# A change to a kernel

A Trainium2 kernel in raw Bass. Each change is traced through the code before it is run; then its result is given, and at the end why.

## The inputs

From the reference program:

~~~python
D_MODEL = 1024
BATCH = 1
SEQ = 1024
DEPTH = 1
DEC_BATCH = 8
DEC_SEQ = 8
PAST_LEN = 4096
PAGE_SIZE = 128
ATT_HEADS = 8
N_KV_HEADS = 2
HEAD_DIM = 64
ATT_WIDTH = ATT_HEADS * HEAD_DIM
ROPE_THETA = 500000.0
IDX_HEADS = 8
IDX_DIM = 64
TOPK_MAX = 256
Q_BLOCK = 128
GDN_HEADS = 4
GDN_DK = 128
GDN_DV = 128
GDN_WIDTH = GDN_HEADS * GDN_DV
GDN_CONV_DIM = 2 * GDN_HEADS * GDN_DK + GDN_WIDTH
CONV_K = 4
GDN_CHUNK = 64
MIX_WIDTH = ATT_WIDTH + GDN_WIDTH
D_FF = 2816
LN_EPS = 1e-5
NORM_EPS = 1e-6
DEEP_ALPHA = (2 * DEPTH) ** 0.25
DEEP_BETA = (8 * DEPTH) ** -0.25
SPLITS = (ATT_WIDTH, N_KV_HEADS * HEAD_DIM, N_KV_HEADS * HEAD_DIM, IDX_HEADS * IDX_DIM, IDX_DIM, IDX_HEADS,
          GDN_CONV_DIM, GDN_WIDTH, GDN_HEADS, GDN_HEADS)
IN_WIDTH = sum(SPLITS)
SPLIT_POINTS = tuple(int(s) for s in np.cumsum(SPLITS)[:-1])
kernel_name = 'dsa_gdn_macaron_deepnorm_step'
~~~

The reference program's inputs, by name, type and shape:

~~~text
x_prompt: float32 [1, 1024, 1024]
x_sample: float32 [8, 8, 1024]
cache_k: float32 [1, 320, 128, 2, 64]
cache_v: float32 [1, 320, 128, 2, 64]
cache_kidx: float32 [1, 320, 128, 64]
state_gdn: float32 [1, 8, 4, 128, 128]
state_conv: float32 [1, 8, 3, 1536]
page_table: int32 [8, 32]
ffn1_w_gate: float32 [1, 1024, 2816]
ffn1_w_up: float32 [1, 1024, 2816]
ffn1_w_down: float32 [1, 2816, 1024]
ln1_g: float32 [1, 1024]
ln1_b: float32 [1, 1024]
w_in: float32 [1, 1024, 3408]
conv_w: float32 [1, 4, 1536]
a_log: float32 [1, 4]
dt_bias: float32 [1, 4]
gdn_norm_w: float32 [1, 128]
w_o: float32 [1, 1024, 1024]
ln2_g: float32 [1, 1024]
ln2_b: float32 [1, 1024]
ffn2_w_gate: float32 [1, 1024, 2816]
ffn2_w_up: float32 [1, 1024, 2816]
ffn2_w_down: float32 [1, 2816, 1024]
ln3_g: float32 [1, 1024]
ln3_b: float32 [1, 1024]
~~~

## The kernel

This version passes the check below. Parts that the changes do not touch are left out, as marked.

~~~python
from contextlib import ExitStack
import numpy as np
import concourse.bass as bass
from concourse import mybir
F32 = mybir.dt.float32
F32R = mybir.dt.float32r
BF16 = mybir.dt.bfloat16
I32 = mybir.dt.int32
ALU = mybir.AluOpType
ACT = mybir.ActivationFunctionType
AX = mybir.AxisListType
P = 128
D = 1024
KT = D // P
PROMPT = 1024
DEC_B, DEC_T = 8, 8
SAMPLE = DEC_B * DEC_T
NT = PROMPT + SAMPLE
SLICES = 3
SL = 364
USED = (SL, SL, NT - 2 * SL)
TP = SLICES * SL
TILES = 9
D_FF = 2816
FB = D_FF // P
CHUNKS = FB // 2
ALPHA = 2.0 ** 0.25
LN_EPS = 1e-5
NORM_EPS = 1e-6
def tile_width(t):
    return P if t < PROMPT // P else SAMPLE
def slices(t):
    return [slice(s * SL, (s + 1) * SL) for s in range(t)]
class Scope:
    def __init__(self, nc, ctx, name, side="left"):
        self.nc, self.ctx, self.name, self.side = nc, ctx, name, side
    def sb(self, name, shape, dt=F32):
        return self.ctx.enter_context(self.nc.sbuf_tensor(f"{self.name}_{name}", shape, dt, side=self.side))
    def ps(self, name, shape, dt=F32):
        return self.ctx.enter_context(self.nc.psum_tensor(f"{self.name}_{name}", shape, dt))
    def sem(self, name):
        return self.nc.alloc_semaphore(f"{self.name}_{name}")
class Named(dict):
    def __init__(self, sc):
        super().__init__()
        self.sc = sc
    def __missing__(self, name):
        self[name] = self.sc.sem(name)
        return self[name]
def three_pass(pe, out, w_hi, w_lo, x_hi, x_lo, ks, start=True, stop=True):
    last = None
# ... lines 52 to 57 left out
def load_tokens(nc, x_prompt, x_sample, ident, res, x_hi, x_lo, raws, w_gate, w_up):
    with ExitStack() as ctx:
        sc = Scope(nc, ctx, "load")
        rows = sc.sb("rows", [P, 2, D])
        turned = sc.ps("turned", [P, 2, KT, P])
        rows_in = [sc.sem("rows_in0"), sc.sem("rows_in1")]
        turned_done, hi_done, lo_done, res_done, pads = (sc.sem(n) for n in (
            "turned_done", "hi_done", "lo_done", "res_done", "pads"))
        block = ctx.enter_context(nc.Block())
        @block.sync
        def _(sp):
            for t in range(TILES):
                w = tile_width(t)
                src = x_prompt[0, t * P:(t + 1) * P, :] if t < TILES - 1 else x_sample.rearrange("b t d -> (b t) d")
                if t >= 2:
                    sp.wait_ge(turned_done, t - 1)
                sp.dma_start(rows[0:w, t % 2, :], src).then_inc(rows_in[t % 2], 16)
        @block.gpsimd
        def _(pool):
            load_first(pool, raws, w_gate, w_up, sc.sem("first_in"))
        @block.tensor
        def _(pe):
            for t in range(TILES):
                w = tile_width(t)
                pe.wait_ge(rows_in[t % 2], 16 * (t // 2 + 1))
# ... lines 83 to 88 left out
                last.then_inc(turned_done, 1)
        @block.scalar
        def _(act):
            for t in range(TILES):
                w, c = tile_width(t), t * P
                act.wait_ge(turned_done, t + 1)
                act.activation(x_hi[:, :, c:c + w], turned[:, t % 2, :, 0:w], ACT.Copy).then_inc(hi_done, 1)
        @block.vector
        def _(dve):
            for buf in (x_hi, x_lo, res):
                dve.memset(buf[:, :, NT:TP].bitcast(F32) if buf is not res else buf[:, :, NT:TP], 0.0)
            for t in range(TILES):
                w, c = tile_width(t), t * P
                dve.wait_ge(hi_done, t + 1)
                dve.tensor_scalar(res[:, :, c:c + w], turned[:, t % 2, :, 0:w], ALPHA, None,
                                  ALU.mult).then_inc(res_done, 1)
                dve.tensor_tensor(x_lo[:, :, c:c + w], turned[:, t % 2, :, 0:w],
                                  x_hi[:, :, c:c + w].bitcast(F32), ALU.subtract).then_inc(lo_done, 1)
def first_weights(sc, name):
    return {k: sc.sb(f"{name}_raw_{k}", [P, 1024]) for k in "gu"}
def load_first(eng, raws, w_gate, w_up, sem):
    for kind, w in (("g", w_gate), ("u", w_up)):
# ... lines 111 to 119 stand in the diff
        lo = {k: sc.sb(f"lo_{k}", [P, 1024], F32R) for k in "gu"}
        d_hi = sc.sb("hi_d", [P, 2, 1024], F32R)
        d_lo = sc.sb("lo_d", [P, 2, 1024], F32R)
        act_buf = sc.sb("hidden", [P, 2, TP])
        h_hi = sc.sb("h_hi", [P, 2, 2, TP], F32R)
# ... lines 125 to 130 stand in the diff
        gate_filled, up_filled, down_filled = (sc.sem(n) for n in ("gate_filled", "up_filled", "down_filled"))
        silu_done, mul_done, hhi_done, hlo_done, added_a, added_b = (sc.sem(n) for n in (
            "silu_done", "mul_done", "hhi_done", "hlo_done", "added_a", "added_b"))
        filled = {"g": gate_filled, "u": up_filled}
        block = ctx.enter_context(nc.Block())
        def weight_block(w, n):
            return w[0, :, bass.ts(n, P)].rearrange("(k p) f -> p k f", p=P)
        def load(eng, kind, n, first):
            if not first:
                eng.wait_ge(wlo_done[kind], n)
            if kind == "d":
                src = w_down[0, bass.ts(n, P), :]
                dst = raw["d"][:, :]
            else:
                src = weight_block(w_gate if kind == "g" else w_up, n)
                dst = raw[kind][:, :].rearrange("p (k f) -> p k f", k=KT)
            eng.dma_start(dst, src).then_inc(raw_in[kind], 16)
        @block.sync
        def _(sp):
            with sp.Fori(1, FB) as n:
                load(sp, "g", n, False)
                load(sp, "u", n, False)
# ... lines 153 to 158 stand in the diff
            with pool.Fori(1, FB - 2) as n:
                load(pool, "d", n, False)
        @block.tensor
        def _(pe):
            def gates(g, par, first=False):
                for fb in range(2):
                    n = g * 2 + fb
                    pe.wait_ge(wlo_done["g"], n + 1)
                    if fb == 1 or not first:
                        pe.wait_ge(silu_done, n)
                    if fb == 0 and not first:
                        pe.wait_ge(added_a, g * 4 - 4)
                    three_pass(pe, ps_a, lambda k: hi["g"][:, k * P:(k + 1) * P],
                               lambda k: lo["g"][:, k * P:(k + 1) * P],
                               lambda k: x_hi[:, k], lambda k: x_lo[:, k], range(KT)).then_inc(gate_filled, 1)
                    pe.wait_ge(wlo_done["u"], n + 1)
                    if fb == 1 or not first:
                        pe.wait_ge(mul_done, n)
                    if fb == 0 and not first:
                        pe.wait_ge(added_b, g * 4 - 4)
# ... lines 179 to 184 stand in the diff
                    pe.wait_ge(wlo_done["u"], FB + 1)
                else:
                    pe.wait_ge(wlo_done["d"], d * 2 + 2)
                pe.wait_ge(hlo_done, d * 2 + 2)
                if last:
                    pe.wait_ge(added_a, d * 4)
                    pe.wait_ge(added_b, d * 4)
                for m in range(8):
# ... lines 193 to 196 left out
                    else:
                        pe.wait_ge(added_a if m % 2 == 0 else added_b, d * 4 + m // 2)
# ... lines 199 to 204 left out
            gates(0, 0, first=True)
            with pe.Fori(0, CHUNKS // 2) as i:
                gates(i * 2 + 1, 1)
                down(i * 2, 0)
# ... lines 209 to 216 stand in the diff
                gates(i * 2 + 2, 0, False, False)
                down(i * 2 + 1, False)
            gates(CHUNKS - 2, 1, False, False)
            down(CHUNKS - 3, False)
            gates(CHUNKS - 1, 0, False, True)
            down(CHUNKS - 2, False, True)
            down(CHUNKS - 1, True)
        @block.scalar
        def _(act):
            def weight_hi(kind, n, first=False):
                if not first:
                    act.wait_ge(raw_in[kind], n * 16)
                    act.wait_ge(filled[kind], n)
# ... lines 230 to 239 stand in the diff
                    act.wait_ge(gate_filled, n + 1)
                    if not first:
                        act.wait_ge(hlo_done, n - 1)
                    act.activation(act_buf[:, fb, :].rearrange("p (s c) -> p s c", s=SLICES), ps_a[:, :, 0:SL],
                                   ACT.Silu).then_inc(silu_done, 1)
                    if not (last and fb == 1):
                        weight_hi("g", n + 1)
                    act.wait_ge(mul_done, n + 1)
                    if not first:
                        act.wait_ge(down_filled, g * 8 - 8)
                    act.activation(h_hi[:, par, fb, :], act_buf[:, fb, :], ACT.Copy).then_inc(hhi_done, 1)
                    if not (last and fb == 1):
# ... lines 252 to 281 stand in the diff
                    if not (last and fb == 1):
                        weight_lo("g", n + 1)
                    dve.wait_ge(silu_done, n + 1)
                    dve.wait_ge(up_filled, n + 1)
                    hid = act_buf[:, fb, :].rearrange("p (s c) -> p s c", s=SLICES)
                    dve.tensor_tensor(hid, hid, ps_b[:, :, 0:SL], ALU.mult).then_inc(mul_done, 1)
                    dve.wait_ge(hhi_done, n + 1)
                    dve.tensor_tensor(h_lo[:, par, fb, :], act_buf[:, fb, :], h_hi[:, par, fb, :].bitcast(F32),
# ... lines 290 to 316 stand in the diff
def norm(nc, name, g, b, ident, ones_mean, res, x_hi, x_lo, resid_out=None, early=None, store=None):
    with ExitStack() as ctx:
        sc = Scope(nc, ctx, name)
        gb = sc.sb("gb", [P, 2, KT])
        sq = sc.sb("sq", [P, 2, KT, SL])
        eps = sc.sb("eps", [P, 1])
        table = sc.sb("table", [P, 1])
        rstd = sc.sb("rstd", [P, SLICES, SL])
        mean = sc.ps("mean", [P, SLICES, 512])
        var = sc.ps("var", [P, 2, 512])
        if store is not None:
            turned = sc.ps("turned", [P, 3, 4, P])
            rows = sc.sb("rows", [P, 3, D])
        s = Named(sc)
        block = ctx.enter_context(nc.Block())
        cols = slices(SLICES)
        last_slice = [((t + 1) * P - 1 if t < TILES - 1 else NT - 1) // SL for t in range(TILES)]
        @block.sync
        def _(sp):
            column_load(sp, gb[:, 0, :], g[0], s["gb_in"])
            column_load(sp, gb[:, 1, :], b[0], s["gb_in"])
            if resid_out is not None:
                for i in range(SLICES):
                    for h in range(2):
                        sp.wait_ge(s["made"], KT * i + 4 * h + 4)
                        sp.dma_start(resid_out[4 * h:4 * h + 4, :, cols[i]].rearrange("k p c -> p k c"),
                                     res[:, 4 * h:4 * h + 4, cols[i]]).then_inc(s["res_out"], 16)
                sp.wait_ge(s["res_out"], 32 * SLICES)
            if early is not None:
                early(sp, s["early_in"])
            if store is not None:
                y_prompt, y_sample = store
                for t in range(TILES):
                    w = tile_width(t)
                    dst = (y_prompt[0, t * P:(t + 1) * P, :] if t < TILES - 1
                           else y_sample.rearrange("b t d -> (b t) d"))
                    sp.wait_ge(s["copied"], 2 * t + 2)
                    sp.dma_start(dst, rows[0:w, t % 3, :]).then_inc(s[f"out_done{t % 3}"], 16)
# ... lines 355 to 357 left out
        def _(pe):
# ... lines 359 to 363 left out
            def variances(i):
                pe.wait_ge(s["squared"], i + 1)
                if i >= 2:
                    pe.wait_ge(s["std_done"], i - 1)
                for k in range(KT):
                    last = pe.matmul(var[:, i % 2, 0:SL], ones_mean[:, :], sq[:, i % 2, k, :],
                                     start=k == 0, stop=k == KT - 1)
                last.then_inc(s["var_done"], 1)
# ... lines 372 to 395 left out
        def _(act):
# ... lines 397 to 405 left out
            def shift(i, h):
                act.wait_ge(s["squared"], i + 1)
                act.wait_ge(s["scaled"], 2 * i + h + 1)
                for k in range(4 * h, 4 * h + 4):
                    act.activation(res[:, k, cols[i]], res[:, k, cols[i]], ACT.Identity, scale=gb[:, 0, k:k + 1],
                                   bias=gb[:, 1, k:k + 1]).then_inc(s["made"], 1)
                if x_hi is not None:
                    act.wait_ge(s["made"], KT * i + 4 * h + 4)
                    act.activation(x_hi[:, 4 * h:4 * h + 4, cols[i]], res[:, 4 * h:4 * h + 4, cols[i]], ACT.Copy
                                   ).then_inc(s["hi_done"], 1)
# ... lines 416 to 431 left out
        def _(dve):
            def centre(i):
                dve.wait_ge(s["mean_done"], i + 1)
                dve.tensor_tensor(res[:, :, cols[i]], res[:, :, cols[i]],
                                  mean[:, i, 0:SL].unsqueeze(1).to_broadcast([P, KT, SL]),
                                  ALU.subtract).then_inc(s["centred"], 1)
            def invert(i):
                dve.wait_ge(s["std_done"], i + 1)
                dve.reciprocal(rstd[:, i, :], rstd[:, i, :]).then_inc(s["inverted"], 1)
            def scale(i):
                dve.wait_ge(s["inverted"], i + 1)
                dve.wait_ge(s["squared"], i + 1)
                dve.wait_ge(s["centred"], i + 1)
                for h in range(2):
                    r = res[:, 4 * h:4 * h + 4, cols[i]]
                    dve.tensor_tensor(r, r, rstd[:, i, :].unsqueeze(1).to_broadcast([P, 4, SL]), ALU.mult
                                      ).then_inc(s["scaled"], 1)
            def low(i, h):
                if x_hi is not None:
                    dve.wait_ge(s["hi_done"], 2 * i + h + 1)
                    dve.wait_ge(s["made"], KT * i + 4 * h + 4)
                    x = slice(4 * h, 4 * h + 4)
                    dve.tensor_tensor(x_lo[:, x, cols[i]], res[:, x, cols[i]], x_hi[:, x, cols[i]].bitcast(F32),
                                      ALU.subtract)
            def copy(i):
                for t in range(TILES):
# ... lines 458 to 460 left out
                    for half in range(2):
                        n = 2 * t + half
                        dve.wait_ge(s["turned_done"], n + 1)
                        if t >= 3:
                            dve.wait_ge(s[f"out_done{t % 3}"], 16 * (t // 3))
                        dve.tensor_copy(rows[0:w, t % 3, half * 512:half * 512 + 512].rearrange(
                            "p (k f) -> p k f", k=4), turned[0:w, n % 3, :, :]).then_inc(s["copied"], 1)
            dve.memset(eps[:, :], LN_EPS).then_inc(s["eps_set"], 1)
# ... lines 469 to 476 left out
            scale(1)
            copy(0)
            low(1, 0)
            invert(2)
            scale(2)
            low(1, 1)
            copy(1)
# ... lines 484 to 489 stand in the diff
CONV_K = 4
QKV_BLOCKS = 12
W_Q, W_K, W_V, W_QI, W_KI, W_WI, W_QKV, W_Z, W_BA = 0, 512, 640, 768, 1280, 1344, 1352, 2888, 3400
ROT = HD // 4
# ... lines 494 to 502 left out
def rope_tables():
    half = ROT // 2
# ... lines 505 to 513 left out
def index_work():
# ... lines 515 to 517 left out
    for c, pair in enumerate(pairs):
        for h in range(0, 8, 2):
            for part, head in ((0, h), (1, h + 1), (0, h + 1), (1, h)):
                t, lo, hi = pair[part]
                work.append((2 * c + part, t, head, lo, hi))
    return work
INDEX_FROM, INDEX_TO = 7, 12
SEARCH_BITS = {14: 2, 15: 2, 16: 1, 17: 2, 18: 2, 19: 2, 20: 4, 21: 1, 22: 2, 23: 2, 24: 3, 25: 3, 26: 3, 27: 3}
def spare_slots(n, k):
# ... lines 527 to 532 left out
    if INDEX_FROM <= n < INDEX_TO:
        first = (n - INDEX_FROM) * 16 + 2 * k
# ... lines 535 to 542 left out
def project(nc, w_in, cos_in, sin_in, causal_in, conv_w, state_conv, a_log, dt_bias, ident, ones, x_hi, x_lo,
# ... lines 544 to 548 left out
    before = {}
# ... lines 550 to 553 left out
    with ExitStack() as ctx:
        sc = Scope(nc, ctx, "proj")
        raw = sc.sb("raw", [P, 2, 1024])
# ... lines 557 to 575 left out
        ps = [sc.ps("ps_a", [P, SLICES, 512]), sc.ps("ps_b", [P, SLICES, 512])]
# ... lines 577 to 582 left out
        rows = shared[0:27, TILES * P + TP:TILES * P + TP + QKV_BLOCKS * P]
# ... lines 584 to 587 left out
        block = ctx.enter_context(nc.Block())
        arrived, total, vec_blocks = [], [0, 0], [0]
        for n, (kind, _, parts) in enumerate(plan):
# ... lines 591 to 838 left out
            def weight_lo(n):
                dve.wait_ge(s["whi_done"], n + 1)
                if plan[n][0] == "wba":
                    v = lambda b: b[:, n % 2, :].rearrange("p (k f) -> p k f", k=KT)[:, :, 0:16]
                    dve.tensor_tensor(v(w_lo), v(raw), v(w_hi).bitcast(F32), ALU.subtract).then_inc(s["wlo_done"], 1)
                else:
                    dve.tensor_tensor(w_lo[:, n % 2, :], raw[:, n % 2, :], w_hi[:, n % 2, :].bitcast(F32),
                                      ALU.subtract).then_inc(s["wlo_done"], 1)
# ... lines 847 to 1012 left out
        sc = Scope(nc, ctx, "delta")
        cur = sc.sb("cur", [P, 2, 12, P])
        q_n, m, x, tt, gu, x1, o = (sc.sb(n, [P, 2, GH, P]) for n in ("q_n", "m", "x", "tt", "gu", "x1", "o"))
# ... lines 1016 to 1025 left out
        block = ctx.enter_context(nc.Block())
        @block.sync
        def _(sp):
            for c in range(n_chunks):
                if c >= 2:
                    sp.wait_ge(s["turned"], c - 1)
                sp.dma_start(cur[:, c % 2], qkv_in[:, :, c * P:(c + 1) * P]).then_inc(s[f"staged{c % 2}"], 16)
            sp.wait_ge(s["state_done"], n_chunks)
            sp.dma_start(state_out, state[:, :, :]).then_inc(s["state_stored"], 16)
            sp.wait_ge(s["state_stored"], 16)
        @block.gpsimd
        def _(pool):
            def store(c):
                pool.wait_ge(s["o_done"], c + 1)
                pool.dma_start(o_out[c], o[:, c % 2].rearrange("p h v -> p (h v)")).then_inc(s[f"o_stored{c % 2}"], 16)
            for c in range(n_chunks):
                store(c)
            for g in range(2):
                pool.wait_ge(s[f"o_stored{g}"], 16 * pairs)
# ... lines 1045 to 1393 left out
    cols = slice(PROMPT, NT)
    upper, strict, causal_t, levels = masks
    with ExitStack() as ctx:
        sc = Scope(nc, ctx, "sdelta")
# ... lines 1398 to 1405 left out
        gu, x1, m, pt, x, y, tt = (sc.sb(i, [n, GH, n]) for i in ("gu", "x1", "m", "pt", "x", "y", "tt"))
# ... lines 1407 to 1419 left out
        block = ctx.enter_context(nc.Block())
        state_rows = state[:, :, :, :].rearrange("p b h v -> p (b h) v")
        @block.sync
        def _(sp):
            sp.dma_start(cur[:, :, :], qkv_in[:, :, cols]).then_inc(s["staged"], 16)
            sp.dma_start(state_rows, state_in.rearrange("b h k v -> k (b h) v")).then_inc(s["state_loaded"], 16)
            sp.wait_ge(s["o_done"], 1)
            sp.dma_start(o_out, o[:, :, :].rearrange("p h v -> p (h v)")).then_inc(s["stored"], 16)
            for h in range(GH):
                sp.wait_ge(s["state_added"], h + 1)
                sp.dma_start(state_out[:, h].rearrange("b k v -> k b v"), state[:, :, h, :]).then_inc(s["stored"], 16)
            sp.wait_ge(s["stored"], 16 * (GH + 1))
        @block.gpsimd
        def _(pool):
            for dst, src in later_tables:
                pool.dma_start(dst, src).then_inc(s["later_in"], 16)
# ... lines 1436 to 1554 left out
                dve.tensor_tensor(dst[:, :, :], src[0:n], over_cols(scale, P), ALU.mult).then_inc(s["scaled"], 1)
# ... lines 1556 to 1608 left out
PAGES = 32
# ... lines 1610 to 1630 left out
    _, numbers = nc.values_load_multi_w_load_instructions(pages[0:1, slot:slot + 4], engines=(engine,))
# ... lines 1632 to 1635 left out
    pairs, chunks, bufs = DEC_B // 2, PAGES // 4, 8
# ... lines 1637 to 1642 left out
        sc = Scope(nc, ctx, "ixs")
        raw = sc.sb("raw", [P, bufs, 4, P])
# ... lines 1645 to 1654 left out
        turned = sc.ps("turned", [P, 2, 512])
        dots = sc.ps("dots", [P, 2, 512])
        total = sc.ps("total", [P, 2, 512])
# ... lines 1658 to 1661 left out
        block = ctx.enter_context(nc.Block())
# ... lines 1663 to 1671 left out
        def _(sp):
            for n in range(total_steps):
                load_step(sp, mybir.EngineType.SP, "sp", n)
        @block.gpsimd
        def _(pool):
            for n in range(total_steps):
                load_step(pool, mybir.EngineType.Pool, "pool", n)
# ... lines 1679 to 1805 left out
    cols = []
    for _, w, total, eng in items:
        a = eng == "act"
        cols.append([w - TOPK + 1, 2 * TOPK - 1 - w, 2 if a else 1, -total if a else 0])
    table = np.broadcast_to(np.array(cols, np.float32).T[None], (P, 4, len(cols)))
# ... lines 1811 to 1820 left out
        self.table, self.bits = sc.sb(f"{name}_table", [P, 4, n]), sc.sb(f"{name}_bits", [P, TOP_BITS + n], I32)
        self.found, self.cand, self.hit, self.low, self.high = (
            sc.sb(f"{name}_{i}", [P, n], I32) for i in ("found", "cand", "hit", "low", "high"))
# ... lines 1824 to 1826 left out
        t, w, _, _ = self.items[i]
# ... lines 1828 to 1875 left out
        found, low, high, hit = (x[:, :] for x in (self.found, self.low, self.high, self.hit))
# ... lines 1877 to 1916 left out
        self.parts = sc.sb(f"{name}_parts", [P, 2 * ACT_PARTS])
# ... lines 1918 to 1951 left out
    for k, (n, a, _) in enumerate(slots):
# ... lines 1953 to 1958 left out
        sc = Scope(nc, ctx, "att")
        probs = sc.sb("probs", [P, 2, 2, PROMPT])
        probs_t = sc.sb("probs_t", [P, 2, 2, 8, P])
        peak, low = sc.sb("peak", [P, 4]), sc.sb("low", [P, 4])
# ... lines 1963 to 1971 left out
        turned = sc.ps("turned", [P, 2, 4, P])
# ... lines 1973 to 1975 left out
        block = ctx.enter_context(nc.Block())
# ... lines 1977 to 1979 left out
        def _(sp):
            for i, t in enumerate(order + [TILES - 1]):
                cols = slice(t * P, t * P + tile_width(t))
                sp.dma_start(q[:, :, cols], q_in[:, :, cols].rearrange("j p c -> p j c")).then_inc(s[f"q_in{i}"], 16)
            sp.wait_ge(s[f"q_in{TILES - 1}"], 16)
# ... lines 1985 to 2212 left out
    pairs, chunks, bufs, lag = DEC_B // 2, PAGES // 4, 4, 10
    total = pairs * chunks
    owner = {0: ("sp", "sp", "act", "sp"), 1: ("act", "pool", "pool", "pool")}
    with ExitStack() as ctx:
        sc = Scope(nc, ctx, "ats")
# ... lines 2218 to 2228 left out
        low = sc.sb("low", [P, 2])
        sums = sc.sb("sums", [P, 2, chunks + 1])
        norm = sc.sb("norm", [P, 2])
        out = sc.sb("out", [P, 2, HD])
        turned = sc.ps("turned", [P, 2, 512])
# ... lines 2234 to 2239 left out
        block = ctx.enter_context(nc.Block())
# ... lines 2241 to 2276 left out
        def _(sp):
            for j in range(4):
                sp.dma_start(q[:, j, :], q_in[j, :, PROMPT:NT]).then_inc(s["q_in"], 16)
            load_all(sp, mybir.EngineType.SP, "sp")
        @block.gpsimd
        def _(pool):
            load_all(pool, mybir.EngineType.Pool, "pool")
# ... lines 2284 to 2509 left out
def mixer_output(nc, w_o, res_in, mix_hi, mix_lo, res):
    with ExitStack() as ctx:
        sc = Scope(nc, ctx, "wo")
        raw = sc.sb("raw", [P, 2, 1024])
        w_hi = sc.sb("w_hi", [P, 2, 1024], F32R)
        w_lo = sc.sb("w_lo", [P, 2, 1024], F32R)
        ps = [sc.ps("ps_a", [P, SLICES, 512]), sc.ps("ps_b", [P, SLICES, 512])]
        s = Named(sc)
        block = ctx.enter_context(nc.Block())
# ... lines 2519 to 2531 left out
        def _(pool):
            for par in range(2):
                pool.wait_ge(s[f"raw_in{par}"], 48)
            for m in range(KT):
                pool.dma_start(res[:, m, :], res_in[m]).then_inc(s["res_in"], 16)
# ... lines 2537 to 2566 left out
        def _(dve):
# ... lines 2568 to 2572 left out
            def low(m):
                dve.wait_ge(s["hi_made"], m + 1)
                dve.tensor_tensor(w_lo[:, m % 2, :], raw[:, m % 2, :], w_hi[:, m % 2, :].bitcast(F32),
                                  ALU.subtract).then_inc(s["lo_made"], 1)
# ... lines 2577 to 2605 left out
def load_constants(nc, name, pairs, casts=(), zeros=()):
    with ExitStack() as ctx:
        sc = Scope(nc, ctx, name)
        s = Named(sc)
        block = ctx.enter_context(nc.Block())
        @block.sync
        def _(sp):
            for dst, src in pairs:
                sp.dma_start(dst, src).then_inc(s["in"], 16)
            sp.wait_ge(s["in"], 16 * len(pairs))
        @block.vector
        def _(dve):
            for buf in zeros:
                dve.memset(buf[:, :, :], 0.0)
            dve.wait_ge(s["in"], 16 * len(pairs))
            for dst, src in casts:
                dve.tensor_copy(dst, src)
def decoder_step(nc, a, t, out):
# ... lines 2624 to 2626 left out
    res_d = dram("scratch_res", [KT, P, TP])
# ... lines 2628 to 2630 left out
    with ExitStack() as ctx:
        sc = Scope(nc, ctx, "main")
        ident, ones, ones_mean = (sc.sb(n, [P, P]) for n in ("ident", "ones", "ones_mean"))
        with nc.cleanup_on_exit():
            load_constants(nc, "tables", [(ident[:, :], t["ident"]), (ones[:, :], t["ones"]),
                                          (ones_mean[:, :], t["ones_mean"])])
        with ExitStack() as keep:
            with ExitStack() as c1:
                m = Scope(nc, c1, "first")
                x_hi = m.sb("x_hi", [P, KT, TP], F32R)
                x_lo = m.sb("x_lo", [P, KT, TP], F32R)
# ... lines 2642 to 2655 stand in the diff
                wi_tok = r.sb("wi_tok", [P, TILES, 8])
                beta, gate = r.sb("beta", [P, TILES, GH]), r.sb("gate", [P, TILES, GH])
                unit = r.sb("unit", [P, TILES, 8])
                qi_s = r.sb("qi_s", [P, 4, SAMPLE])
# ... lines 2660 to 2673 left out
            with ExitStack() as c2:
# ... lines 2675 to 2679 left out
                squares = b.sb("squares", [P, TILES, GH])
                with ExitStack() as c3:
                    bias_p = Scope(nc, c3, "cut", side="right").sb("bias_p", [P, sum(WIDTHS)], BF16)
                    scores_s = Scope(nc, c3, "index", side="right").sb("scores_s", [P, WIDE])
# ... lines 2684 to 2725 left out
                    with nc.cleanup_on_exit():
                        attend_prompt(nc, ident[:, :], ident_bf[:, :], later_bf[:, :], q, k_t, v_tok, top_s,
                                      bias_p, bias_s, mix_hi, mix_lo, a["gdn_norm_w"], q_d, z_d, o_d, squares)
                with nc.cleanup_on_exit():
                    attend_sample(nc, ident[:, :], a["cache_k"].rearrange("l n p k d -> l n p (k d)"),
                                  a["cache_v"].rearrange("l n p k d -> l n p (k d)"), q_d, k_t, v_tok, sel_bf, pages,
                                  bias_s, mix_hi, mix_lo)
# ... lines 2733 to 2738 stand in the diff
                norm(nc, "ln2", a["ln2_g"], a["ln2_b"], ident, ones_mean, res, mix_hi, mix_lo,
# ... lines 2740 to 2749 stand in the diff
_OUTS = {"y_prompt": (1, 1024, 1024), "y_sample": (8, 8, 1024), "k_prompt": (1, 1, 1024, 2, 64),
         "v_prompt": (1, 1, 1024, 2, 64), "kidx_prompt": (1, 1, 1024, 64), "gdn_prompt": (1, 1, 4, 128, 128),
         "conv_prompt": (1, 1, 3, 1536), "k_sample": (1, 8, 8, 2, 64), "v_sample": (1, 8, 8, 2, 64),
# ... lines 2753 to 2766 left out
~~~

## The check

Each version is built for the chip and then run in the instruction-level simulator with its race detector on. The run must end, and the outputs must be finite and agree with the reference within bounds. A version can fail by a data race, a semaphore race, a deadlock, NaN or inf, wrong values, a read of memory that it has not written, or a refusal by the build. The simulator fills memory that was never written with NaN and refuses most reads of bytes that still belong to an earlier tile. The race detector takes semaphore waits and drains, with what follows from them, as order. Queue order serves between TensorE's matmuls and transposes, except in the row-tile case below; on another engine it does not order a compute instruction's write after an earlier compute instruction's read, whatever the distance. It also counts as data races, when nothing orders them, two engines on one PSUM bank and 32-partition quadrant, reads included; two matmuls from different row tiles of one tiling mode into one bank and quadrant; and two Pool instructions in which different Q7 cores both read or both write the same 16 partitions, the cores being counted from each operand's start partition. A wait on an engine's compute instruction covers its earlier compute instructions. Most reads of SBUF or PSUM bytes last written under another tensor's name are refused, padding included.

## Change 1, to the kernel above

~~~diff
--- before.py
+++ after.py
@@ -111,9 +111,14 @@
         eng.dma_start(raws[kind][:, :].rearrange("p (k f) -> p k f", k=KT),
                       w[0, :, 0:P].rearrange("(k p) f -> p k f", p=P)).then_inc(sem, 16)
     eng.wait_ge(sem, 32)
-def ffn(nc, name, w_gate, w_up, w_down, res, x_hi, x_lo, raws, weigh=False):
+def ffn(nc, name, w_gate, w_up, w_down, res, x_hi, x_lo, raws, ident, ones_mean, rstd_tok, rstd=None, weigh=False,
+        rows_in=()):
     with ExitStack() as ctx:
         sc = Scope(nc, ctx, name)
+        total = sc.sb("total", [P, TP])
+        row_mean = sc.sb("row_mean", [P, 2])
+        eps, table = sc.sb("eps", [P, 1]), sc.sb("table", [P, 1])
+        var = sc.sb("var", [P, TILES])
         raw = dict(raws, d=sc.sb("raw_d", [P, 1024]))
         res_scaled, pads_set = sc.sem("res_scaled"), sc.sem("pads_set")
         hi = {k: sc.sb(f"hi_{k}", [P, 1024], F32R) for k in "gu"}
@@ -125,6 +130,9 @@
         h_lo = sc.sb("h_lo", [P, 2, 2, TP], F32R)
         ps_a = sc.ps("ps_a", [P, SLICES, 512])
         ps_b = sc.ps("ps_b", [P, SLICES, 512])
+        stat = sc.ps("stat", [P, 2, 512])
+        cols = slices(SLICES)
+        s = Named(sc)
         raw_in = {k: sc.sem(f"raw_in_{k}") for k in "gud"}
         whi_done = {k: sc.sem(f"whi_done_{k}") for k in "gud"}
         wlo_done = {k: sc.sem(f"wlo_done_{k}") for k in "gud"}
@@ -153,6 +161,10 @@
             for k, kind in enumerate("gu"):
                 sp.wait_ge(wlo_done[kind], FB)
                 sp.dma_start(raw[kind][:, :], w_down[0, bass.ts(FB - 2 + k, P), :]).then_inc(raw_in[kind], 16)
+            for dst, src in rows_in:
+                sp.dma_start(dst, src).then_inc(s["rows_in"], 16)
+            if rows_in:
+                sp.wait_ge(s["rows_in"], 16 * len(rows_in))
         @block.gpsimd
         def _(pool):
             load(pool, "d", 0, True)
@@ -179,6 +191,37 @@
                     three_pass(pe, ps_b, lambda k: hi["u"][:, k * P:(k + 1) * P],
                                lambda k: lo["u"][:, k * P:(k + 1) * P],
                                lambda k: x_hi[:, k], lambda k: x_lo[:, k], range(KT)).then_inc(up_filled, 1)
+                    if first:
+                        residual_means((0, 1) if fb == 0 else (2,))
+            def residual_means(parts):
+                for i in parts:
+                    if i == 0:
+                        pe.wait_ge(s["residual_summed"], KT - 1)
+                    if i == 2:
+                        pe.wait_ge(s["centred"], 1)
+                    pe.matmul(stat[:, i % 2, 0:SL], ones_mean[:, :], total[:, cols[i]], start=True, stop=True
+                              ).then_inc(s["mean_done"], 1)
+            def variances():
+                for part, squares in enumerate((total, act_buf[:, 1])):
+                    if part == 0:
+                        pe.wait_ge(s["stat_cleared"], 1)
+                        pe.wait_ge(s["squares_summed"], KT - 2)
+                    else:
+                        pe.wait_ge(s["squared"], KT)
+                    for t in range(TILES):
+                        w = tile_width(t)
+                        last = pe.matmul(stat[0:w, part, t:t + 1],
+                                         squares[:, t * P:t * P + w], ones_mean[:, 0:1], start=True, stop=True)
+                    last.then_inc(s["var_done"], 1)
+                if rstd is None:
+                    return
+                pe.wait_ge(s["inverted"], 1)
+                flat = ps_a[:, :, :].rearrange("p s c -> p (s c)")
+                for t in range(TILES):
+                    w = tile_width(t)
+                    last = pe.transpose(flat[:, t * P:t * P + w], rstd_tok[0:w, t:t + 1].to_broadcast([w, P]),
+                                        ident[0:w, 0:w])
+                last.then_inc(s["spread"], 1)
             def down(d, par, last=False):
                 if last:
                     pe.wait_ge(wlo_done["g"], FB + 1)
@@ -209,8 +252,11 @@
                 gates(i * 2 + 2, 0)
                 down(i * 2 + 1, 1)
             down(CHUNKS - 1, 0, last=True)
-        def per_chunk(eng, gates, down):
+            pe.wait_ge(added_a, CHUNKS * 4)
+            variances()
+        def per_chunk(eng, gates, down, begin):
             gates(0, 0, True, False)
+            begin()
             with eng.Fori(0, CHUNKS // 2 - 1) as i:
                 gates(i * 2 + 1, 1, False, False)
                 down(i * 2, False)
@@ -230,10 +276,11 @@
                 act.activation(hi[kind][:, :], raw[kind][:, :], ACT.Copy).then_inc(whi_done[kind], 1)
             def down_hi(d, first=False):
                 for k in range(2):
-                    act.wait_ge(raw_in["d"], (d * 2 + k + 1) * 16)
+                    act.wait_ge(s["row_mean_made"], d * 2 + k + 1)
                     if not first:
                         act.wait_ge(down_filled, d * 8)
-                    act.activation(d_hi[:, k, :], raw["d"][:, :], ACT.Copy).then_inc(whi_done["d"], 1)
+                    act.activation(d_hi[:, k, :], raw["d"][:, :], ACT.Identity, bias=row_mean[:, k:k + 1]
+                                   ).then_inc(whi_done["d"], 1)
             def gates(g, par, first, last):
                 for fb in range(2):
                     n = g * 2 + fb
@@ -252,30 +299,82 @@
                         weight_hi("u", n + 1)
             weight_hi("g", 0, first=True)
             weight_hi("u", 0, first=True)
-            down_hi(0, first=True)
             if weigh:
                 for k in range(KT):
                     act.activation(res[:, k, :], res[:, k, :], ACT.Copy, scale=ALPHA).then_inc(res_scaled, 1)
             def down(d, last, one_left=False):
                 if one_left:
-                    for kind in "gu":
-                        act.wait_ge(raw_in[kind], FB * 16)
+                    for k, kind in enumerate("gu"):
+                        act.wait_ge(s["row_mean_made"], d * 2 + k + 3)
                         act.wait_ge(filled[kind], FB)
-                        act.activation(hi[kind][:, :], raw[kind][:, :], ACT.Copy).then_inc(whi_done[kind], 1)
+                        act.activation(hi[kind][:, :], raw[kind][:, :], ACT.Identity, bias=row_mean[:, k:k + 1]
+                                       ).then_inc(whi_done[kind], 1)
                 elif not last:
                     down_hi(d + 1)
-            per_chunk(act, gates, down)
+                else:
+                    squares()
+            def squares():
+                act.wait_ge(s["eps_set"], 1)
+                act.activation(table[:, :], eps[:, :], ACT.Sqrt)
+                act.wait_ge(hlo_done, FB)
+                act.wait_ge(s["centred"], SLICES)
+                for m in range(KT):
+                    act.wait_ge(added_a if m % 2 == 0 else added_b, (CHUNKS - 1) * 4 + m // 2 + 1)
+                    if m >= 3:
+                        act.wait_ge(s["squares_summed"], m - 2)
+                    act.activation(total[:, :] if m == 0 else act_buf[:, m % 2, :], res[:, m, :], ACT.Square
+                                   ).then_inc(s["squared"], 1)
+                act.wait_ge(s["var_added"], 1)
+                act.activation(var[:, :], var[:, :], ACT.Sqrt, bias=eps[:, :]).then_inc(s["rooted"], 1)
+                if rstd is not None:
+                    act.wait_ge(s["spread"], 1)
+                    act.activation(rstd[:, 512:NT], ps_a[:, :, :].rearrange("p s c -> p (s c)")[:, 512:NT],
+                                   ACT.Copy)
+            per_chunk(act, gates, down, lambda: down_hi(0, first=True))
         @block.vector
         def _(dve):
             def weight_lo(kind, n):
                 dve.wait_ge(whi_done[kind], n + 1)
                 dve.tensor_tensor(lo[kind][:, :], raw[kind][:, :], hi[kind][:, :].bitcast(F32),
                                   ALU.subtract).then_inc(wlo_done[kind], 1)
+            def mean_of_rows(n, k, buf):
+                dve.tensor_reduce(row_mean[:, k:k + 1], buf, AX.X, ALU.add).then_inc(s["row_summed"], 1)
+                dve.wait_ge(s["row_summed"], n + 1)
+                dve.tensor_scalar(row_mean[:, k:k + 1], row_mean[:, k:k + 1], -1.0 / D, None, ALU.mult
+                                  ).then_inc(s["row_mean_made"], 1)
             def down_lo(d):
                 for k in range(2):
+                    dve.wait_ge(raw_in["d"], (d * 2 + k + 1) * 16)
+                    mean_of_rows(d * 2 + k, k, raw["d"][:, :])
                     dve.wait_ge(whi_done["d"], d * 2 + k + 1)
-                    dve.tensor_tensor(d_lo[:, k, :], raw["d"][:, :], d_hi[:, k, :].bitcast(F32),
-                                      ALU.subtract).then_inc(wlo_done["d"], 1)
+                    dve.wait_ge(s["row_mean_made"], d * 2 + k + 1)
+                    dve.scalar_tensor_tensor(d_lo[:, k, :], raw["d"][:, :], row_mean[:, k:k + 1],
+                                             d_hi[:, k, :].bitcast(F32), ALU.add, ALU.subtract
+                                             ).then_inc(wlo_done["d"], 1)
+            def centre(i):
+                dve.wait_ge(s["mean_done"], i + 1)
+                dve.tensor_tensor(res[:, :, cols[i]], res[:, :, cols[i]],
+                                  stat[:, i % 2, 0:SL].unsqueeze(1).to_broadcast([P, KT, SL]),
+                                  ALU.subtract).then_inc(s["centred"], 1)
+            def sum_squares(m):
+                dve.wait_ge(s["squared"], m + 1)
+                if m >= 2:
+                    dve.wait_ge(s["squares_summed"], m - 1)
+                dve.tensor_tensor(total[:, :], total[:, :], act_buf[:, m % 2, :], ALU.add
+                                  ).then_inc(s["squares_summed"], 1)
+            def invert():
+                dve.wait_ge(s["var_done"], 1)
+                dve.tensor_copy(var[:, :], stat[:, 0, 0:TILES]).then_inc(s["var_copied"], 1)
+                dve.wait_ge(s["var_copied"], 1)
+                dve.wait_ge(s["var_done"], 2)
+                dve.tensor_tensor(var[:, :], var[:, :], stat[:, 1, 0:TILES], ALU.add
+                                  ).then_inc(s["var_added"], 1)
+                dve.wait_ge(s["rooted"], 1)
+                dve.reciprocal(rstd_tok[:, :], var[:, :]).then_inc(s["inverted"], 1)
+                if rstd is not None:
+                    dve.memset(rstd[:, NT:TP], 0.0)
+                    dve.wait_ge(s["spread"], 1)
+                    dve.tensor_copy(rstd[:, 0:512], ps_a[:, 0, :])
             def gates(g, par, first, last):
                 for fb in range(2):
                     n = g * 2 + fb
@@ -290,27 +389,53 @@
                                       ALU.subtract).then_inc(hlo_done, 1)
                     if not (last and fb == 1):
                         weight_lo("u", n + 1)
+                    if first:
+                        for i in (0, 1) if fb == 0 else (2,):
+                            centre(i)
+            def last_lo(k):
+                kind = "gu"[k]
+                dve.wait_ge(whi_done[kind], FB + 1)
+                dve.wait_ge(s["row_mean_made"], FB - 1 + k)
+                dve.scalar_tensor_tensor(lo[kind][:, :], raw[kind][:, :], row_mean[:, k:k + 1],
+                                         hi[kind][:, :].bitcast(F32), ALU.add, ALU.subtract
+                                         ).then_inc(wlo_done[kind], 1)
             def down(d, last, one_left=False):
                 dve.wait_ge(added_a, d * 4)
                 dve.wait_ge(added_b, d * 4)
+                dve.wait_ge(s["centred"], SLICES)
+                if last:
+                    dve.memset(stat[:, :, 0:TILES], 0.0).then_inc(s["stat_cleared"], 1)
                 for m in range(8):
-                    if one_left and m == 4:
-                        weight_lo("g", FB)
-                        weight_lo("u", FB)
+                    if one_left and m in (2, 3):
+                        dve.wait_ge(raw_in["gu"[m - 2]], FB * 16)
+                        mean_of_rows(FB - 4 + m, m - 2, raw["gu"[m - 2]][:, :])
+                    if one_left and m in (4, 5):
+                        last_lo(m - 4)
                     dve.wait_ge(down_filled, d * 8 + m + 1)
                     r = res[:, m, :].rearrange("p (s c) -> p s c", s=SLICES)
                     dve.scalar_tensor_tensor(r, (ps_a if m % 2 == 0 else ps_b)[:, :, 0:SL], 0.5, r,
                                              ALU.mult, ALU.add).then_inc(added_a if m % 2 == 0 else added_b, 1)
-                if not last and not one_left:
+                    if last and 2 <= m < KT - 1:
+                        sum_squares(m - 1)
+                    if last and m == KT - 2:
+                        sum_squares(m)
+                if last:
+                    invert()
+                elif not one_left:
                     down_lo(d + 1)
             for ps in (ps_a, ps_b):
                 dve.memset(ps[:, SLICES - 1, USED[-1]:SL], 0.0).then_inc(pads_set, 1)
             weight_lo("g", 0)
             weight_lo("u", 0)
-            down_lo(0)
-            if weigh:
-                dve.wait_ge(res_scaled, KT)
-            per_chunk(dve, gates, down)
+            dve.memset(eps[:, :], LN_EPS).then_inc(s["eps_set"], 1)
+            for k in range(1, KT):
+                if weigh:
+                    dve.wait_ge(res_scaled, k + 1)
+                if k >= 2:
+                    dve.wait_ge(s["residual_summed"], k - 1)
+                dve.tensor_tensor(total[:, :], res[:, 0, :] if k == 1 else total[:, :], res[:, k, :], ALU.add
+                                  ).then_inc(s["residual_summed"], 1)
+            per_chunk(dve, gates, down, lambda: down_lo(0))
 def column_load(eng, dst, vec, sem):
     with eng.bass.allow_non_contiguous_dma(reason="a kilobyte or so of scales"):
         eng.dma_start(dst, vec.rearrange("(k p) -> p k", p=P)).then_inc(sem, 16)
@@ -484,6 +609,106 @@
             low(2, 0)
             low(2, 1)
             copy(2)
+def apply_norm(nc, name, g, b, rstd, res, x_hi, x_lo, resid_out):
+    with ExitStack() as ctx:
+        sc = Scope(nc, ctx, name)
+        gb = sc.sb("gb", [P, 2, KT])
+        s = Named(sc)
+        block = ctx.enter_context(nc.Block())
+        @block.sync
+        def _(sp):
+            column_load(sp, gb[:, 0, :], g[0], s["gb_in"])
+            column_load(sp, gb[:, 1, :], b[0], s["gb_in"])
+            for k in range(0, KT, 2):
+                sp.wait_ge(s["made"], k + 2)
+                sp.dma_start(resid_out[k:k + 2].rearrange("k p c -> p k c"), res[:, k:k + 2, :]
+                             ).then_inc(s["res_out"], 16)
+            sp.wait_ge(s["res_out"], 16 * KT // 2)
+        @block.scalar
+        def _(act):
+            for k in range(KT):
+                act.wait_ge(s["scaled"], k + 1)
+                act.activation(x_hi[:, k, :], res[:, k, :], ACT.Identity, bias=gb[:, 1, k:k + 1]
+                               ).then_inc(s["hi_done"], 1)
+                act.activation(res[:, k, :], res[:, k, :], ACT.Identity, bias=gb[:, 1, k:k + 1]
+                               ).then_inc(s["made"], 1)
+        @block.vector
+        def _(dve):
+            def scale(k):
+                dve.scalar_tensor_tensor(res[:, k, :], res[:, k, :], gb[:, 0, k:k + 1], rstd[:, :],
+                                         ALU.mult, ALU.mult).then_inc(s["scaled"], 1)
+            def low(k):
+                dve.wait_ge(s["hi_done"], k + 1)
+                dve.wait_ge(s["made"], k + 1)
+                dve.tensor_tensor(x_lo[:, k, :], res[:, k, :], x_hi[:, k, :].bitcast(F32), ALU.subtract)
+            dve.wait_ge(s["gb_in"], 32)
+            scale(0)
+            for k in range(1, KT):
+                scale(k)
+                low(k - 1)
+            low(KT - 1)
+def store_norm(nc, name, ident, g_row, b_row, rstd_tok, res, y_prompt, y_sample):
+    banks, bufs = 6, 4
+    with ExitStack() as ctx:
+        sc = Scope(nc, ctx, name)
+        rows = sc.sb("rows", [P, bufs, D])
+        turned = sc.ps("turned", [P, banks, 4, P])
+        s = Named(sc)
+        block = ctx.enter_context(nc.Block())
+        own_shift = [t for t in range(TILES) if t % 2 == 0]
+        @block.sync
+        def _(sp):
+            for t in range(TILES):
+                w = tile_width(t)
+                dst = y_prompt[0, t * P:(t + 1) * P, :] if t < TILES - 1 else y_sample.rearrange("b t d -> (b t) d")
+                if t in own_shift:
+                    sp.wait_ge(s["shifted_dve"], own_shift.index(t) + 1)
+                else:
+                    sp.wait_ge(s["shifted_pool"], t // 2 + 1)
+                sp.dma_start(dst, rows[0:w, t % bufs, :]).then_inc(s[f"out_done{t % bufs}"], 16)
+            for r in range(bufs):
+                sp.wait_ge(s[f"out_done{r}"], 16 * ((TILES - r + bufs - 1) // bufs))
+        @block.tensor
+        def _(pe):
+            for t in range(TILES):
+                w = tile_width(t)
+                for half in range(2):
+                    n = 2 * t + half
+                    if n >= banks:
+                        pe.wait_ge(s["scaled"], n - banks + 1)
+                    for k in range(4):
+                        last = pe.transpose(turned[0:w, n % banks, k, :], res[:, half * 4 + k, t * P:t * P + w],
+                                            ident[:, :])
+                    last.then_inc(s["turned_done"], 1)
+        @block.gpsimd
+        def _(pool):
+            for t in range(1, TILES, 2):
+                w = tile_width(t)
+                pool.wait_ge(s["scaled"], 2 * t + 2)
+                pool.tensor_tensor(rows[0:w, t % bufs, :], rows[0:w, t % bufs, :], b_row[0:w, :], ALU.add
+                                   ).then_inc(s["shifted_pool"], 1)
+        @block.vector
+        def _(dve):
+            def shift(t):
+                w = tile_width(t)
+                dve.wait_ge(s["scaled"], 2 * t + 2)
+                dve.tensor_tensor(rows[0:w, t % bufs, :], rows[0:w, t % bufs, :], b_row[0:w, :], ALU.add
+                                  ).then_inc(s["shifted_dve"], 1)
+            for t in range(TILES):
+                w = tile_width(t)
+                for half in range(2):
+                    n = 2 * t + half
+                    part = slice(half * 512, half * 512 + 512)
+                    dve.wait_ge(s["turned_done"], n + 1)
+                    if t >= bufs:
+                        dve.wait_ge(s[f"out_done{t % bufs}"], 16 * (t // bufs))
+                    dve.scalar_tensor_tensor(rows[0:w, t % bufs, part],
+                                             turned[0:w, n % banks, :, :].rearrange("p k f -> p (k f)"),
+                                             rstd_tok[0:w, t:t + 1], g_row[0:w, part], ALU.mult, ALU.mult
+                                             ).then_inc(s["scaled"], 1)
+                if t - 1 in own_shift:
+                    shift(t - 1)
+            shift(TILES - 1)
 HD = 64
 ATT_H = 8
 GH = 4
@@ -2642,14 +2867,16 @@
                 with ExitStack() as c2:
                     res = Scope(nc, c2, "first").sb("res", [P, KT, TP])
                     raws = first_weights(Scope(nc, c2, "first"), "ffn1")
+                    rstd = Scope(nc, c2, "first").sb("rstd", [P, TP])
+                    rstd_tok = Scope(nc, c2, "first").sb("rstd_tok", [P, TILES])
                     with nc.cleanup_on_exit():
                         load_tokens(nc, a["x_prompt"], a["x_sample"], ident, res, x_hi, x_lo, raws,
                                     a["ffn1_w_gate"], a["ffn1_w_up"])
                     with nc.cleanup_on_exit():
                         ffn(nc, "ffn1", a["ffn1_w_gate"], a["ffn1_w_up"], a["ffn1_w_down"], res, x_hi, x_lo,
-                            raws)
+                            raws, ident, ones_mean, rstd_tok, rstd=rstd)
                     with nc.cleanup_on_exit():
-                        norm(nc, "ln1", a["ln1_g"], a["ln1_b"], ident, ones_mean, res, x_hi, x_lo, resid_out=res_d)
+                        apply_norm(nc, "ln1", a["ln1_g"], a["ln1_b"], rstd, res, x_hi, x_lo, res_d)
                 r = Scope(nc, keep, "main", side="right")
                 k_t, ki_t = r.sb("k_t", [P, TP]), r.sb("ki_t", [P, TP])
                 v_tok = r.sb("v_tok", [P, TILES, P])
@@ -2733,6 +2960,8 @@
         with ExitStack() as c2:
             res = Scope(nc, c2, "second").sb("res", [P, KT, TP])
             raws = first_weights(Scope(nc, c2, "second"), "ffn2")
+            rstd_tok, g_row, b_row = (Scope(nc, c2, "second").sb(n, shape) for n, shape in (
+                ("rstd_tok", [P, TILES]), ("g_row", [P, D]), ("b_row", [P, D])))
             with nc.cleanup_on_exit():
                 mixer_output(nc, a["w_o"], res_d, mix_hi, mix_lo, res)
             with nc.cleanup_on_exit():
@@ -2740,10 +2969,11 @@
                      early=lambda eng, sem: load_first(eng, raws, a["ffn2_w_gate"], a["ffn2_w_up"], sem))
             with nc.cleanup_on_exit():
                 ffn(nc, "ffn2", a["ffn2_w_gate"], a["ffn2_w_up"], a["ffn2_w_down"], res, mix_hi, mix_lo,
-                    raws, weigh=True)
+                    raws, ident, ones_mean, rstd_tok, weigh=True,
+                    rows_in=[(g_row[:, :], a["ln3_g"].partition_broadcast(P)[:, 0, :]),
+                             (b_row[:, :], a["ln3_b"].partition_broadcast(P)[:, 0, :])])
             with nc.cleanup_on_exit():
-                norm(nc, "ln3", a["ln3_g"], a["ln3_b"], ident, ones_mean, res, None, None,
-                     store=(out["y_prompt"], out["y_sample"]))
+                store_norm(nc, "ln3", ident, g_row, b_row, rstd_tok, res, out["y_prompt"], out["y_sample"])
 _INS = ["x_prompt", "x_sample", "cache_k", "cache_v", "cache_kidx", "state_gdn", "state_conv", "page_table",
         "ffn1_w_gate", "ffn1_w_up", "ffn1_w_down", "ln1_g", "ln1_b", "w_in", "conv_w", "a_log", "dt_bias",
         "gdn_norm_w", "w_o", "ln2_g", "ln2_b", "ffn2_w_gate", "ffn2_w_up", "ffn2_w_down", "ln3_g", "ln3_b"]
~~~

### Trace

1. The hunks in order.
- `ffn` gains SBUF `total`, `row_mean`, `eps`, `table`, `var`.
- PSUM `stat` [P,2,512] and named semaphores `s`.
- SP: `rows_in` DMAs.
- PE: `residual_means` and `variances` into `stat`; transposes of `rstd_tok` into `ps_a`.
- PE tail: wait on `added_a`, then `variances()`; `begin()` moves `down_hi(0)`/`down_lo(0)` after `gates(0)`.
- ACT: `down_hi` waits on `row_mean_made` instead of `raw_in["d"]` and adds a bias; `squares()`.
- DVE: `mean_of_rows`, `centre`, `sum_squares`, `invert`, `last_lo`, residual sum.
- New `apply_norm` and `store_norm`.
- `decoder_step`: `rstd`, `rstd_tok`, `g_row`, `b_row`; ln1 and ln3 replaced.

2. Space. PSUM: 3 + 3 + 2 = 8 banks, exactly full. SBUF in ffn1, bytes per partition: constants 1536, `x_hi`/`x_lo`/`res` 3 × 34944, raws 8192, `rstd` 4368, `rstd_tok` 36. Inside `ffn`: 4368 + 4096 + 4 × 8192 + 8736 + 2 × 17472 + 52 = 84964. Total 203928. The Trainium skill, "SBUF — State Buffer", gives about 208 KiB (212992) usable. ffn2 swaps `rstd` for 8192 of rows, which gives 207752 if `mix_hi`/`mix_lo` match `x_hi`. Their allocation is left out. No refusal follows from the printed lines.

3. Residual mean. Sums k = 1..7 each wait for the previous one (`residual_summed` k−1) and end at 7, the PE's wait `KT - 1`. Means 0 and 1 go to banks 0 and 1 of `stat`. Mean 2 reuses bank 0 after `pe.wait_ge(s["centred"], 1)`. `centre(i)` waits `mean_done` i+1, which follows all reads of `res` by the sums. `centre(1)` reads bank 1 while PE writes bank 0, so there is no shared bank. Is there a cycle? `centre(0)` comes after `weight_lo("u", 1)`, which needs nothing of the PE later than `up_filled` 1, incremented before the PE waits on `centred`. None forms.

4. `row_mean` and the dropped `raw_in["d"]` wait. ACT now waits `row_mean_made` n+1, which follows `dve.wait_ge(raw_in["d"], (n+1)*16)`, so the DMA has landed. Can the reduce for n = 2 overwrite column 0 while n = 0 still reads it? Load 2 waited `wlo_done["d"]` ≥ 2, which covers both DVE reads and, through `whi_done`, ACT's. The same holds for n = 10 and n = 19.

5. Last pair, d = 9. `raw_in["g"]` counts 21 loop loads plus one, 22 × 16 = `FB * 16`. `mean_of_rows(20, 0)` and `(21, 1)` bring `row_mean_made` to 21 and 22. ACT waits d·2+k+3 = 21, 22, and `last_lo` waits FB−1+k = 21, 22. The earlier reads of `row_mean` in `down_lo(9)` precede `weight_lo("g", 21)` on DVE, and SP waited on that increment before its DMA. The counts agree and the rewrite is ordered.

6. Squares, d = 10. ACT m = 0 writes `total` after `centred` 3, which follows the PE's last read of it. `act_buf` is free after `hlo_done` 22. Slots: m = 1→1, 2→0, 3→1 (waits `squares_summed` 1), 7→1 (waits 5). DVE runs sums 1..5 at m = 2..6, then sum 6: six in all, matching `KT - 2`. Sum 5 needs `squared` 6, which needs `added_b` 43 (from m = 5) and `squares_summed` 3; both are already issued. Sum 6 needs `added_a` 44, issued at m = 6. Nothing stalls.

7. Variances. `dve.memset(stat[:, :, 0:TILES], 0.0)` follows the wait on `centred` 3. It fills partitions 64..127 of column 8, which the 64-wide tile never writes, so `var` holds 0 there and sqrt(eps) is finite. The repeated `start=True` clears written-bits, not data, according to the Trainium skill, "PSUM — Partial Sum Buffer". DVE copies bank 0 at `var_done` 1 while PE writes bank 1. `var_copied`, `var_added` and `rooted` chain the in-place updates of `var` and the read by the reciprocal.

8. Spread. Transposes write columns t·128..+w of `ps_a`, ending at 1088, each within one bank. The 64-row tile has bank 2 to itself. The prior reads are covered by `added_a` 44. After `spread`, DVE reads bank 0 and ACT reads columns 512:1088 in banks 1 and 2. `rstd` gets 0:512, 512:1088 and the memset 1088:1092, so all 1092 columns are written. On a step-0 broadcast as a transpose input, the Trainium skill does not say; the verdict does not rest on it.

9. `apply_norm`, DVE and SP. `gb_in` 32 covers both loads and reaches ACT through `scaled`. `low(k)` waits `hi_done` and `made`. The stores wait `made` 2, 4, 6, 8 and `res_out` ends at 64. These accesses are ordered.

10. `apply_norm`, ACT, k = 0. After `act.wait_ge(s["scaled"], 1)` come two instructions:
`act.activation(x_hi[:, k, :], res[:, k, :], ACT.Identity, ...).then_inc(s["hi_done"], 1)` reads `res[:, 0, :]`.
`act.activation(res[:, k, :], res[:, k, :], ACT.Identity, ...).then_inc(s["made"], 1)` writes the same 4368 bytes per partition.
Does anything order the write after that read? No wait stands between the two lines. `hi_done` is waited on only by DVE in `low`. The wait on `scaled` precedes both and says nothing of the first activation's completion. The check states that on engines other than TensorE, queue order does not put a write after an earlier read. The replaced `shift` in `norm` wrote `res` first and read it for `x_hi` only after `act.wait_ge(s["made"], ...)`; that wait went with the block. The pair is unordered at k = 0, and equally at k = 4 and k = 7: a write-after-read race on `res`.

11. `store_norm`, briefly. Bank n % 6 is reused after `scaled` n−5, so n = 6 waits 1 and n = 17 waits 12. Slot t % 4 is reused after `out_done` 16·(t//4). DVE shifts t = 0, 2, 4, 6, 8 and Pool shifts t = 1, 3, 5, 7, each after `scaled` 2t+2. The final waits are 48, 32, 32, 32. `g_row` and `b_row` land before ffn2's SP finishes. No fault appears here.

12. Weighing. The ffn1 changes close on printed waits, and the printed allocations fit. The open points are the broadcast transpose operand and the unprinted size of `mix_hi`/`mix_lo`; either could only produce a build refusal, and neither is shown to. The fault of step 10 is present on every schedule and is met in ln1, directly after ffn1. The forecast is a data race on `res[:, 0, :]` between the two ScalarE activations of `apply_norm`.

Verdict before the run: it fails with a data race (chance of passing: 7 in 100).

### Result

The version passed the check. It also gave the right result on a Trainium2 chip.

## Why change 1 passed

A near version failed with a data race:

~~~text
PsumBankConflict: PSUM bank conflict (core 0): PE WRITE(ffn1_stat) and the earlier DVE READ(ffn1_stat) both use PSUM bank 7, partitions 0-31, and nothing orders them: the earlier instruction is DVE instruction #284 and engine PE is only synchronized with DVE instructions through #283.
Prior Instruction I-2368 : DVE TensorCopy wait:S[ffn1_var_done]>=1 out=[dt.float32@ffn1_var_set:[[9, 128], [1, 9]]] in=[dt.float32@ffn1_stat_set+512:[[1024, 128], [1, 9]]]  update:S[ffn1_var_copied]++1
[cut]
~~~

From that version to this one:

~~~diff
--- before.py
+++ after.py
@@ -211,5 +211,5 @@
                     for t in range(TILES):
                         w = tile_width(t)
-                        last = pe.matmul(stat[0:w, 1, part * TILES + t:part * TILES + t + 1],
+                        last = pe.matmul(stat[0:w, part, t:t + 1],
                                          squares[:, t * P:t * P + w], ones_mean[:, 0:1], start=True, stop=True)
                     last.then_inc(s["var_done"], 1)
@@ -329,5 +329,5 @@
                 if rstd is not None:
                     act.wait_ge(s["spread"], 1)
-                    act.activation(rstd[:, NT // 2:NT], ps_a[:, :, :].rearrange("p s c -> p (s c)")[:, NT // 2:NT],
+                    act.activation(rstd[:, 512:NT], ps_a[:, :, :].rearrange("p s c -> p (s c)")[:, 512:NT],
                                    ACT.Copy)
             per_chunk(act, gates, down, lambda: down_hi(0, first=True))
@@ -365,8 +365,8 @@
             def invert():
                 dve.wait_ge(s["var_done"], 1)
-                dve.tensor_copy(var[:, :], stat[:, 1, 0:TILES]).then_inc(s["var_copied"], 1)
+                dve.tensor_copy(var[:, :], stat[:, 0, 0:TILES]).then_inc(s["var_copied"], 1)
                 dve.wait_ge(s["var_copied"], 1)
                 dve.wait_ge(s["var_done"], 2)
-                dve.tensor_tensor(var[:, :], var[:, :], stat[:, 1, TILES:2 * TILES], ALU.add
+                dve.tensor_tensor(var[:, :], var[:, :], stat[:, 1, 0:TILES], ALU.add
                                   ).then_inc(s["var_added"], 1)
                 dve.wait_ge(s["rooted"], 1)
@@ -375,5 +375,5 @@
                     dve.memset(rstd[:, NT:TP], 0.0)
                     dve.wait_ge(s["spread"], 1)
-                    dve.tensor_copy(rstd[:, 0:NT // 2], ps_a[:, :, :].rearrange("p s c -> p (s c)")[:, 0:NT // 2])
+                    dve.tensor_copy(rstd[:, 0:512], ps_a[:, 0, :])
             def gates(g, par, first, last):
                 for fb in range(2):
@@ -405,5 +405,5 @@
                 dve.wait_ge(s["centred"], SLICES)
                 if last:
-                    dve.memset(stat[:, 1, 0:2 * TILES], 0.0).then_inc(s["stat_cleared"], 1)
+                    dve.memset(stat[:, :, 0:TILES], 0.0).then_inc(s["stat_cleared"], 1)
                 for m in range(8):
                     if one_left and m in (2, 3):
~~~

The tightest place is the tail of `ffn`, where TensorE and VectorE use `stat` at once. After `dve.wait_ge(s["var_done"], 1)` DVE copies the part-0 sums, while PE, held only by `pe.wait_ge(s["squared"], KT)`, issues the part-1 matmuls. No semaphore orders the two. The bank index keeps them apart: `stat[0:w, part, t:t + 1]` puts part 0 in the first bank and part 1 in the second, and the copy reads `stat[:, 0, 0:TILES]`. The second bank is read only after `dve.wait_ge(s["var_done"], 2)`.

The rule is stated in the check and in the Trainium skill, "PSUM — Partial Sum Buffer": two engines collide on one bank and quadrant even at different columns.

The near version wrote both parts into `stat[0:w, 1, ...]`, columns 0..8 and 9..17. Its message names the copy I-2368, waiting on `ffn1_var_done` ≥ 1 and reading `ffn1_stat` at offset 512, in bank 7, partitions 0-31. The PE instruction is cut off, but the part-0 matmuls end before `var_done` reaches 1, so only the part-1 matmuls can write `stat` unordered against the copy. The memset `stat[:, :, 0:TILES]` follows the new layout and zeroes partitions 64..127 of column 8 in both banks. The other two hunks move the `ps_a` split from 544 to 512; at 544 ACT and DVE would both read the second bank (not run).

The trace in hindsight. Step 10 went wrong: "The pair is unordered at k = 0 ... a write-after-read race on `res`." The lines and the 4368 bytes are quoted correctly, and no wait stands between them. The step applied the check's sentence on a write after an earlier read without noting that the second activation has `res[:, k, :]` as input and output: it reads the bytes it overwrites, directly behind the first reader. The run raised nothing there; the likely reason is this in-place form. One right chip result does not prove the order. The passing `load_tokens` or `norm` offers no printed pair of this kind, so the doubt was fair, but step 12's "present on every schedule" and its forecast of a data race were wrong: the check reported none. Step 10 also said the wait in `shift` "went with the block"; that holds for ln1, while `norm` itself stays for ln2. Steps 7 and 8 closed the bank risks correctly.

To carry over. When a change lets one engine read early results from a PSUM tensor while TensorE still writes later ones, work out the bank of each access, since different columns of one bank still conflict. Before calling a write-after-read race on one engine certain, check whether the writer updates those bytes in place.
